# A change to a kernel

A Trainium2 kernel in raw Bass. Each change is traced through the code before it is run; then its result is given, and at the end why.

## The inputs

From the reference program:

~~~python
D_MODEL = 1024
BATCH = 1
SEQ = 256
DEPTH = 1
N_META = 16
D_SSD = D_MODEL
D_CONF = D_MODEL
D_MIX = D_SSD + D_CONF
SSD_HEADDIM = 64
SSD_HEADS = D_SSD // SSD_HEADDIM
SSD_GROUPS = 4
SSD_HPG = SSD_HEADS // SSD_GROUPS
SSD_STATE = 128
SSD_CONV = 4
SSD_CHUNK = 128
D_XBC = D_SSD + 2 * SSD_GROUPS * SSD_STATE
CONF_KERNEL = 31
D_IN = D_SSD + D_XBC + SSD_HEADS + 2 * D_CONF
PEER_HEADS = 8
PEER_NKEYS = 128
PEER_EXPERTS = PEER_NKEYS * PEER_NKEYS
PEER_DKEY = 256
PEER_TOPK = 16
PEER_BLOCK = 256
EPS = 1e-5
DEPTH_2 = 2
CHUNK = 64
Q_BLOCK = 128
N_MIXERS = 3
NEG_INF = -1e30
REL_BUCKETS = 32
REL_MAX_DIST = 128
REL_HEADS = 16
D_FF = 2816
A_HEADS = 8
A_HD = 64
A_VD = 2 * A_HD
B_HEADS = 16
B_Q_RANK = 256
B_KV_RANK = 256
B_VD = 64
IDX_HEADS = 8
IDX_DIM = 64
TOPK_MAX = 256
C_Q_HEADS = 16
C_KV_HEADS = 2
C_GROUP = C_Q_HEADS // C_KV_HEADS
C_HD = 64
WINDOW = 128
WINDOW_CHUNKS = -(-WINDOW // CHUNK)
C_BEHIND = WINDOW_CHUNKS * CHUNK
_drawn_inputs = setup_inputs
def setup_inputs(seed=0):
    out = dict(first_inputs(seed))
    for name, value in second_inputs(seed + 1).items():
        if name != "x":
            out[name + "_2"] = value
    return out
def setup_inputs(seed=0):
    import zlib
    import numpy as np
    out = dict(_drawn_inputs(seed))
    spreads = {}
    factors = {'ssd_D': 2.938, 'conf_ln_b': 2.92, 'b_q_norm_2': 8.0}
    for name, (base, spread) in spreads.items():
        noise = np.random.default_rng([zlib.crc32(name.encode()), seed]).standard_normal(out[name].shape)
        drawn = base * np.exp(spread * noise) if base else spread * noise
        out[name] = __import__('jax').numpy.asarray(drawn.astype(out[name].dtype))
    for name, factor in factors.items():
        out[name] = (out[name] * factor).astype(out[name].dtype)
    return out
~~~

## The kernel

This version passes the check below. Parts that the changes do not touch are left out, as marked.

~~~python
from contextlib import ExitStack
import numpy as np
import concourse.bass as bass
from concourse import mybir
F32 = mybir.dt.float32
F32R = mybir.dt.float32r
BF16 = mybir.dt.bfloat16
U32 = mybir.dt.uint32
ALU = mybir.AluOpType
ACT = mybir.ActivationFunctionType
AX = mybir.AxisListType.X
P = 128
D = 1024
KD = D // P
SEQ = 256
META = 16
T = META + SEQ
RING = 4
FF_CHUNKS = 2816 // P
SLOT = KD * P
PARTS = 2
# ... lines 22 to 38 left out
GATED_AT = HEADS * TILE_W + 4 * T + TILE_W + 3 * REL + HEADS * P + HEADS
PHASES = [
    ("conf", 16, 8, 16, 4), ("xbc", 16, 8, 16, 4), ("z", 8, 8, 8, 4),
    ("mix_out", 16, 8, 8, 2), ("query", 16, 8, 16, 4),
    ("down", 128, 8, 128, 4), ("up", 128, 8, 0, 4),
    ("ffn1_in", 44, 8, 44, 4), ("ffn1_out", 24, 8, 8, 4),
    ("a_in", 24, 8, 24, 4), ("a_out", 8, 8, 8, 4),
    ("ffn2_in", 44, 8, 44, 4), ("ffn2_out", 24, 8, 8, 4),
    ("ffn3_in", 44, 8, 44, 4), ("ffn3_out", 24, 8, 8, 4),
    ("b_in", 16, 8, 48, 4), ("b_out", 8, 8, 8, 4),
    ("ffn4_in", 44, 8, 44, 4), ("ffn4_out", 24, 8, 8, 4),
]
IN_PARTS = {_name: {"mix_out": 0, "a_out": 0, "b_out": 0, "b_in": 4}.get(_name, _units) for _name, _units, *_ in PHASES}
UNIT0, OUT0, UNITS, SPLIT0 = {}, {}, {}, {}
# ... lines 53 to 59 stand in the diff
VEC = {}
_c = 0
for _name, _n in [("norm_mix", 8), ("ssd_w", 64), ("ssd_b", 16), ("ssd_d", 8), ("ssd_norm", 8),
                  ("conf_w", 8 * CONF_TAPS), ("conf_b", 8), ("ln_g", 8), ("ln_b", 8), ("norm_ffn", 8),
                  ("norm_final", 8), ("dt_bias", 1), ("a_log", 1), ("ln_ffn1", 16), ("ln_mix", 16),
                  ("ln_ffn2", 16), ("qk", 2), ("lam", 4), ("subln", 1), ("latent", 4), ("b_q", 2)]:
    VEC[_name] = _c
    _c += _n
N_VEC = _c
CON = {}
_c = 0
for _name, _n in [("ident", P), ("mean_d", P), ("ones", P), ("mean_256", P), ("mean_64", P),
                  ("mean_128", P), ("upper", P), ("later", P), ("causal", P), ("iota", P), ("eps", 2)]:
    CON[_name] = _c
# ... lines 74 to 102 left out
def build(nc, a, out):
    h_spill = nc.dram_tensor("h_spill", (P, KD, SEQ), F32, kind="Internal").ap()
    bias_rows = nc.dram_tensor("bias_rows", (HEADS, P * REL), F32, kind="Internal").ap()
    with ExitStack() as ctx:
        def sb(name, shape, dt=F32):
            return ctx.enter_context(nc.sbuf_tensor(name, shape, dt))
        def sem(name):
            return ctx.enter_context(nc.semaphore(name))
        with nc.sbuf_tensor("router", [P, KD * T], F32) as router:
            pass
        h = sb("h", [P, KD, T])
        hw_hi = sb("hw_hi", [P, KD, T], F32R)
        hw_lo = sb("hw_lo", [P, KD, T], F32R)
        with nc.sbuf_tensor("hots", [P, KD * T], F32) as hots:
            pass
        with nc.sbuf_tensor("hid_parts", [P, 4, SEQ], F32R) as hid_parts:
            pass
# ... lines 120 to 128 stand in the diff
        top_i = sb("top_i", [P, 2, TOPK], U32)
        top_a = sb("top_a", [P, 2, TOPK], U32)
        ps = ctx.enter_context(nc.psum_tensor("ps", [P, 8, 512], F32))
        ident = con[:, CON["ident"]:CON["ident"] + P]
        def C(name, n=P):
            return con[:, CON[name]:CON[name] + n]
        def V(name, j=0, rows=P):
            return vec[0:rows, VEC[name] + j:VEC[name] + j + 1]
        eps = {EPS_1: con[:, CON["eps"]:CON["eps"] + 1], EPS_2: con[:, CON["eps"] + 1:CON["eps"] + 2]}
        class Carve:
            def __init__(self, base, size):
                self.base, self.at, self.size = base, 0, size
            def __call__(self, *shape):
                n = int(np.prod(shape))
                v = self.base[:, self.at:self.at + n]
                self.at += n
                assert self.at <= self.size, (self.at, self.size)
# ... lines 146 to 154 left out
        def at(v, i):
            if isinstance(i, int):
# ... lines 157 to 160 left out
        unit_done = sem("unit_done")
# ... lines 162 to 167 left out
        def chain(eng, step):
            count = [0]
            def link(ins):
                count[0] += 1
                ins.then_inc(step, 1)
                eng.wait_ge(step, count[0])
            return link
        NORM = {n: i for i, n in enumerate(["mix", "peer", "final", "ffn1", "a", "ffn2", "ffn3", "b", "ffn4"])}
        w_heads = sb("w_heads", [P, KD, 8])
        slot_t = sb("slot_t", [P, 3, SEQ])
        with nc.sbuf_tensor("before", [P, GATED_AT], F32):
            with nc.sbuf_tensor("gated_hi", [P, FF_CHUNKS, T], F32R) as gated_hi:
                with nc.sbuf_tensor("gated_lo", [P, FF_CHUNKS, T], F32R) as gated_lo:
                    pass
        big = sb("big", [P, P * SEQ])
# ... lines 183 to 260 left out
        sel_bf = sb("sel_bf", [P, TILE_W], BF16)
# ... lines 262 to 292 left out
            sem(n) for n in ("lat_ready", "lat_sq", "lat_stat", "lat_std", "lat_done")]
        w_turned, idx_mm, relu_done, sel_ready = [
            sem(n) for n in ("w_turned", "idx_mm", "relu_done", "sel_ready")]
        qa_sq, qa_stat, qa_std, qa_ready, vb_copied = [
            sem(n) for n in ("qa_sq", "qa_stat", "qa_std", "qa_ready", "vb_copied")]
        b_logits, b_soft_in, b_exp, b_p_ready, b_turned, b_copied, b_o_mm, b_o_ready, idx_ready = [
            sem(n) for n in ("b_logits", "b_soft_in", "b_exp", "b_p_ready", "b_turned", "b_copied", "b_o_mm", "b_o_ready", "idx_ready")]
        part_mm, score_step = sem("part_mm"), sem("score_step")
        hi_done = sem("hi_done")
        split_done = sem("split_done")
        hid_hi_done, hid_split, h_spilled, h_back, xn_raw, xn_hi, gated_raw, gated_hi_done, hwf_ready = [
            sem(n) for n in ("hid_hi_done", "hid_split", "h_spilled", "h_back", "xn_raw", "xn_hi", "gated_raw", "gated_hi_done", "hwf_ready")]
        u_stored = [sem("u_stored_0"), sem("u_stored_1")]
        def hid_sq(k):
# ... lines 307 to 321 stand in the diff
        def _(sp):
            def load_unit(name, i, s):
                w = a[name]
                m, c = w.shape[2], w.shape[3]
                src = w[i] if isinstance(i, int) else w[bass.ds(i, 1)].rearrange("a p k c -> (a p) k c")
                sp.dma_start(ring[:, s, 0:m * c], src.rearrange("p k c -> p (k c)")).then_inc(slot_loaded[s], 16)
            def stream(name, first=0, last=None):
# ... lines 329 to 335 stand in the diff
            sp.dma_start(vec[:, :], a["vec"]).then_inc(vec_loaded, 16)
            sp.dma_start(con[:, :], a["con"]).then_inc(con_loaded, 16)
            sp.dma_start(w_heads[:, :, :].rearrange("p k c -> p (k c)"), a["w_heads"]).then_inc(con_loaded, 16)
            sp.dma_start(w_dt.rearrange("p k c -> p (k c)"), a["w_dt"]).then_inc(wdt_loaded, 16)
            for s in range(RING):
                load_unit("conf", s, s)
            stream("conf", 1)
            for name in ("xbc", "z", "mix_out"):
                stream(name)
            sp.wait_ge(hw_ready, 8 * NORM["peer"] + 8)
            sp.dma_start(keys_t.rearrange("p k c -> p (k c)"), a["keys"]).then_inc(keys_loaded, 16)
            sp.wait_ge(acc_free, OUT0["mix_out"] + KD)
            sp.dma_start(h_spill, h[:, :, META:T]).then_inc(h_spilled, 16)
            stream("query")
            stream("down")
            stream("up", 0, 1)
            sp.wait_ge(route_turned, 1)
            sp.wait_ge(h_spilled, 16)
            sp.dma_start(h[:, :, META:T], h_spill).then_inc(h_back, 16)
            sp.dma_start(h[:, :, 0:META], a["meta_2"]).then_inc(meta_loaded, 16)
            stream("up", 1)
            sp.wait_ge(y_acc, 1)
            sp.dma_start(mask[:, 0, :], a["mask"]).then_inc(rel_loaded, 16)
            sp.dma_start(onehot[0:BUCKETS, 0, :], a["onehot"]).then_inc(rel_loaded, 16)
            sp.dma_start(rel_w[0:BUCKETS, 0, :], a["rel"]).then_inc(rel_loaded, 16)
            stream("ffn1_in")
            stream("ffn1_out")
            for name in ("a_in", "a_out", "ffn2_in", "ffn2_out", "ffn3_in", "ffn3_out"):
                stream(name)
# ... lines 365 to 371 stand in the diff
            sp.wait_ge(acc_free, OUT0["ffn4_out"] + KD)
            sp.dma_start(out, h[:, :, META:T]).then_inc(stored, 16)
            sp.wait_ge(stored, 16)
        @block.tensor
        def _(pe):
            def acc_bank(b, n):
                return ps[:, b, 0:n]
            def whole(u_it, s, bank_out, rhs, k0=0, start=True, stop=True):
                pe.wait_ge(slot_loaded[s], u_it * 16)
# ... lines 381 to 394 stand in the diff
            def stats(norm, c0, matrix="mean_d"):
                n = NORM[norm]
                for k in range(KD):
                    pe.wait_ge(sq_ready, 8 * n + k + 1)
                    last = nc.tensor.matmul(ps[:, 4, c0:T], C(matrix), sq[:, k, c0:T], start=k == 0, stop=k == KD - 1)
                last.then_inc(stat_ready, 1)
            def bank_wait(name, i, banks):
                o = OUT0[name] + i
                if o >= 4:
                    pe.wait_ge(acc_free, o - banks + 1 if i >= banks else o - 3 if name in ("xbc", "z") else OUT0[name])
# ... lines 405 to 426 stand in the diff
                pe.wait_ge(acc_free, o0)
                with pe.Fori(0, UNITS[name] // RING) as it:
                    for s in range(RING):
                        if s % 2 == 0:
                            pe.wait_ge(acc_free, it * 2 + (o0 + s // 2 - 1))
                        whole(it + (u0 // RING + 1), s, acc_bank(s // 2, n), rhs, k0=KD * (s % 2),
                              start=s % 2 == 0, stop=s % 2 == 1)
            pe.wait_ge(con_loaded, 32)
            stats("mix", 0)
            pe.wait_ge(hwf_ready, 8)
            pe.wait_ge(wdt_loaded, 16)
            for k in range(KD):
                last = nc.tensor.matmul(ps[0:HEADS, 5, 0:T], w_dt[:, k, :], hw_mix[:, k, :], start=k == 0, stop=k == KD - 1)
# ... lines 440 to 528 left out
            for e in range(KD):
                straight("z", e, normed(META), SEQ, banks=2)
# ... lines 531 to 565 left out
            for t in range(2):
                for b in range(4):
                    i = 4 * t + b
                    pe.wait_ge(acc_free, OUT0["query"] + (16 if t else 4 * b + 4))
# ... lines 570 to 576 left out
            loop_8("down", normed(META), SEQ)
# ... lines 578 to 586 left out
                    pe.wait_ge(gated_hid, n - 1)
                for i in range(4):
                    last = nc.tensor.matmul(ps[:, 6 + b, i * P:(i + 1) * P], hot_b[:, 4 * b + i, :],
                                            hot_a[:, 4 * b + i, :], start=True, stop=True)
                last.then_inc(gates_mm, 1)
            gates(0, 0, True)
            gates(1, 1, True)
            with pe.Fori(1, SEQ // 8) as it:
                gates(it * 2, 0, False)
                gates(it * 2 + 1, 1, False)
            pe.wait_ge(acc_free, OUT0["ffn1_in"])
            pe.wait_ge(gated_hid, SEQ // 4)
            for b in range(4):
                nc.tensor.matmul(ps[:, b, :], zeros, bc(zeros, 1, 4), start=True, stop=False, skip_group_check=True)
# ... lines 601 to 611 stand in the diff
            for b in range(4):
                last = nc.tensor.matmul(ps[:, b, :], zeros, bc(zeros, 1, 4), start=False, stop=True, skip_group_check=True)
            last.then_inc(y_acc, 1)
            stats("final", META)
            pe.wait_ge(cols_ready, 1)
            for hd in range(HEADS):
                for half in range(2):
                    if hd >= 1:
                        pe.wait_ge(u_copied, hd)
                    last = nc.tensor.matmul(ps[:, 5 + half, 0:REL // 2], bias_cols[0:BUCKETS, hd, :],
                                            onehot[0:BUCKETS, 0, half * (REL // 2):(half + 1) * (REL // 2)],
                                            start=True, stop=True)
                last.then_inc(u_mm, 1)
            def ffn(f, c0):
                n = NORM[f"ffn{f}"]
# ... lines 627 to 646 left out
            for half in range(2):
                for c, (t0, n) in enumerate(CHUNKS):
                    i = 3 * half + c
                    pe.wait_ge(acc_free, OUT0["a_in"] + 16 + 4 * half + 4)
# ... lines 651 to 655 left out
            def a_logits(i):
# ... lines 657 to 659 left out
                if i == 0:
                    pe.wait_ge(qk_ready, 16)
                    pe.wait_ge(acc_free, OUT0["a_out"])
# ... lines 663 to 704 left out
            for e in range(KD):
                bank_wait("a_out", e, 4)
                u = UNIT0["a_out"] + e
                whole(u // RING + 1, u % RING, acc_bank(e % 4, T), lambda k: o_a[:, k, :])
            ffn(2, 0)
            ffn(3, 0)
            stats("b", 0)
            pe.wait_ge(hw_ready, 8 * NORM["b"])
            for e in range(4):
                straight("b_in", e, normed(0), T)
            u, o = UNIT0["b_in"] + 4, OUT0["b_in"] + 4
            pe.wait_ge(acc_free, o - 3)
            pe.wait_ge(slot_loaded[u % RING], (u // RING + 1) * 16)
            parts = (hw_hi[:, :, :].bitcast(F32), hw_lo[:, :, :].bitcast(F32))
            for k in range(KD):
                for i, x in enumerate(parts):
                    nc.tensor.matmul(ps[:, 0, 0:T], ring[:, u % RING, k * P:(k + 1) * P], x[:, k, :], start=k + i == 0, stop=k + i == KD)
            pe.wait_ge(acc_free, o - 2)
# ... lines 723 to 729 stand in the diff
                    pe.wait_ge(lat_std, 1)
                for k in range(2):
                    last = nc.tensor.matmul(ps[:, 4, 0:T], C("mean_256"), sq[:, 2 * i + k, :], start=k == 0, stop=k == 1)
                last.then_inc(lat_stat, 1)
            pe.wait_ge(lat_sq, 5)
            pe.wait_ge(lat_std, 2)
            nc.tensor.matmul(ps[:, 4, 0:T], C("mean_64"), sq[:, 4, :], start=True, stop=True).then_inc(lat_stat, 1)
            pe.wait_ge(acc_free, OUT0["b_in"] + 6)
            for t in range(2):
                last = nc.tensor.transpose(ps[:, 5, t * 8:(t + 1) * 8], w_idx[0:8, 0, t * P:(t + 1) * P], ident[0:8, 0:8])
            last.then_inc(w_turned, 1)
            pe.wait_ge(lat_done, 2)
            def up_q(j):
                u = UNIT0["b_in"] + 5 + j
                pe.wait_ge(slot_loaded[u % RING], (u // RING + 1) * 16)
                for b in range(4):
                    o = OUT0["b_in"] + 6 + 4 * j + b
                    pe.wait_ge(acc_free, o - 3)
                    for k in range(2):
                        c0 = (2 * b + k) * P
                        last = nc.tensor.matmul(ps[:, (b + 2) % 4, 0:SEQ], ring[:, u % RING, c0:c0 + P], lat[:, k, META:T],
# ... lines 751 to 757 stand in the diff
            for i in range(8):
                p0 = 64 * (i % 2)
                if i >= 2:
                    pe.wait_ge(relu_done, i - 1)
                q, k = q_idx[p0:p0 + 64, i // 2, :], k_idx[p0:p0 + 64, 0, :]
                b = 6 + i % 2
                nc.tensor.matmul(ps[:, b, 0:TILE_1], q[:, 0:P], k[:, 0:TILE_1], start=True, stop=True)
                nc.tensor.matmul(ps[:, b, TILE_1:TILE_W], q[:, P:SEQ], k, start=True, stop=True).then_inc(idx_mm, 1)
            def q_stat(hd):
                pe.wait_ge(qa_sq, 2 * hd + 2)
                if hd >= 1:
                    pe.wait_ge(qa_std, hd)
                else:
                    pe.wait_ge(lat_std, 3)
# ... lines 772 to 774 left out
            for j in range(1, 10):
                if j < 9:
                    up_q(j)
                if j >= 2:
                    q_stat(2 * (j - 2))
                    q_stat(2 * (j - 2) + 1)
            u = UNIT0["b_in"] + 14
            for k in range(2):
                pe.wait_ge(slot_loaded[(u + k) % RING], ((u + k) // RING + 1) * 16)
            for c, (t0, n) in enumerate(CHUNKS):
                for half in range(2):
                    o = OUT0["b_in"] + 42 + 2 * c + half
                    pe.wait_ge(acc_free, o - 3)
                    for k in range(2):
# ... lines 789 to 795 stand in the diff
                if hd == 0:
                    pe.wait_ge(sel_ready, 1)
                    pe.wait_ge(qa_ready, 2 * HEADS)
                    pe.wait_ge(acc_free, OUT0["b_out"])
                if hd >= 4:
                    pe.wait_ge(b_soft_in, hd - 3)
                b = hd % 4
                for t, (c0, n) in enumerate(((0, TILE_1), (TILE_1, T))):
                    for k in range(2):
                        nc.tensor.matmul(ps[:, b, c0:c0 + n], q_abs[:, 2 * hd + k, t * P:(t + 1) * P], lat[:, 2 + k, 0:n],
                                         start=k == 0, stop=False)
                    last = nc.tensor.matmul(ps[:, b, c0:c0 + n], ident_bf[:, :], sel_bf[:, c0:c0 + n], start=False, stop=True)
                last.then_inc(b_logits, 1)
            def b_value(hd):
# ... lines 810 to 812 left out
                else:
                    pe.wait_ge(acc_free, OUT0["b_out"])
# ... lines 815 to 829 left out
                nc.tensor.matmul(o[:, P:SEQ], v_b[:, 2, e], pb_1[:, hd % 2, SEQ:SEQ + P], start=False, stop=True).then_inc(b_o_mm, 1)
            b_logit(0)
            for hd in range(1, HEADS):
                b_logit(hd)
                b_value(hd - 1)
            b_value(HEADS - 1)
            pe.wait_ge(b_o_ready, KD)
            for e in range(KD):
                bank_wait("b_out", e, 4)
                u = UNIT0["b_out"] + e
                whole(u // RING + 1, u % RING, acc_bank(e % 4, SEQ), lambda k: o_b[:, k, :])
            ffn(4, META)
        @block.vector
        def _(dve):
# ... lines 844 to 853 stand in the diff
                dve.wait_ge(std_ready, n + 1)
                V_.reciprocal(rstd[:, c0:T], std[:, c0:T]).then_inc(rstd_ready, 1)
                dve.wait_ge(rstd_ready, n + 1)
            def gain(base, k, c0):
                g = vec[:, base + k:base + k + 1]
                link(V_.tensor_scalar(hw_hi[:, k, c0:T], h[:, k, c0:T], g, None, ALU.mult))
                V_.scalar_tensor_tensor(hw_lo[:, k, c0:T], h[:, k, c0:T], g, hw_hi[:, k, c0:T].bitcast(F32),
                                        ALU.mult, ALU.subtract).then_inc(hw_ready, 1)
# ... lines 862 to 873 stand in the diff
            def add_three(name, base, c0):
# ... lines 875 to 881 stand in the diff
                        low(name, e + 2)
                    if e % 3 == 2 and base is not None:
                        dve.wait_ge(acc_free, OUT0[name] + j + 1)
                        gain(base, j, c0)
            def add_single(name, base, c0):
                for j in range(KD):
                    V_.tensor_tensor(h[:, j, c0:T], result(name, j, T - c0), h[:, j, c0:T], ALU.add).then_inc(acc_free, 1)
                    dve.wait_ge(acc_free, OUT0[name] + j + 1)
                    gain(base, j, c0)
            dve.wait_ge(h_loaded, 32)
            dve.wait_ge(vec_loaded, 16)
            for k in range(KD):
                V_.tensor_scalar(hw_mix[:, k, :], h[:, k, :], V("norm_mix", k), None, ALU.mult).then_inc(hwf_ready, 1)
# ... lines 895 to 916 left out
            def conv_taps(task):
                j, part = task // 4, task % 4
                if part == 0:
                    link(V_.tensor_scalar(conf[:, j, :], glu[:, j, META:META + SEQ], V("conf_w", j * CONF_TAPS),
                                          V("conf_b", j), ALU.mult, ALU.add))
                for k in range(max(1, 8 * part), min(CONF_TAPS, 8 * part + 8)):
# ... lines 923 to 937 left out
            def xbc_event(i):
                s = i % 4
                V_.tensor_tensor(raw[:, s, SSD_TAPS - 1:], result("xbc", i, T), rstd[:, :], ALU.mult).then_inc(acc_free, 1)
                dve.wait_ge(acc_free, OUT0["xbc"] + i + 1)
# ... lines 942 to 1082 left out
            def step(ins):
                link(ins)
                results[0] += 1
                if results[0] % 7 == 0:
                    low("down", ahead[0])
# ... lines 1088 to 1110 left out
            while ahead[0] % RING != 2:
                low("down", ahead[0])
                ahead[0] += 1
            with dve.Fori(ahead[0] // RING, UNITS["down"] // RING) as it:
                for s in range(RING):
                    low("down", s + 2, it)
# ... lines 1117 to 1125 left out
            def column(row, tok):
                if isinstance(tok, int):
# ... lines 1128 to 1135 left out
            def gate_hidden(n, tok, b):
                dve.wait_ge(gates_mm, n + 1)
                v = (hid[:, :, tok:tok + 4] if isinstance(tok, int) else hid[:, :, bass.ds(tok, 4)]).rearrange("p i t -> p t i")
                V_.tensor_tensor(v, v, ps[:, 6 + b, :].rearrange("p (t i) -> p t i", t=4), ALU.mult).then_inc(gated_hid, 1)
            one_hots(0, 0)
            dve.wait_ge(acc_free, OUT0["up"])
# ... lines 1142 to 1150 left out
            def hidden_low(it, c):
                dve.wait_ge(hid_hi_done, it * 4 + (c + 1))
                b = c % PARTS
# ... lines 1154 to 1157 left out
            with dve.Fori(0, UNITS["up"] // RING - 1) as it:
                for s in range(RING):
                    low("up", s + 2, it)
                    hidden_low(it, s + 2)
            for s in range(UNITS["up"] - RING, UNITS["up"]):
                low("up", s + 2)
                if s + 2 < UNITS["up"]:
# ... lines 1165 to 1167 left out
            for j in range(KD):
                V_.tensor_tensor(h[:, j, META:T], ps[:, j // 2, (j % 2) * SEQ:(j % 2 + 1) * SEQ], h[:, j, META:T],
                                 ALU.add).then_inc(h_ready, 1)
            invert("final", META)
            dve.wait_ge(meta_loaded, 16)
            for j in range(KD):
                V_.scalar_tensor_tensor(h[:, j, META:T], h[:, j, META:T], V("norm_final", j), rstd[:, META:T],
                                        ALU.mult, ALU.mult).then_inc(h_ready, 1)
            dve.wait_ge(rel_loaded, 48)
            V_.tensor_copy(bias_cols[0:BUCKETS, :, :], bc(rel_w[0:BUCKETS, 0, :], 2, P)).then_inc(cols_ready, 1)
            dve.wait_ge(h_ready, 16)
            for k in range(KD):
                gain(VEC["ln_ffn1"], k, 0)
            def ffn(f, c0, base):
# ... lines 1182 to 1192 stand in the diff
                        if s % 2:
                            n = g0 + p + 1
                            dve.wait_ge(acc_free, it * 4 + (OUT0[name] + s + 1))
                            dve.wait_ge(silu_ready, it * 2 + n)
                            V_.tensor_tensor(up_a[:, p, c0:T], up_a[:, p, c0:T], up_b[:, p, c0:T],
                                             ALU.mult).then_inc(gated_raw, 1)
                            dve.wait_ge(gated_raw, it * 2 + n)
                            hi = at(gated_hi, it * 2 + p)[:, c0:T]
                            V_.tensor_copy(hi, up_a[:, p, c0:T]).then_inc(gated_hi_done, 1)
                            dve.wait_ge(gated_hi_done, it * 2 + n)
                            V_.tensor_tensor(at(gated_lo, it * 2 + p)[:, c0:T], up_a[:, p, c0:T], hi.bitcast(F32),
                                             ALU.subtract).then_inc(gated_ready, 1)
                add_three(f"ffn{f}_out", base, c0)
            ffn(1, 0, VEC["ln_mix"])
# ... lines 1207 to 1216 left out
            for e in range(16):
# ... lines 1218 to 1220 left out
                if e == 0:
                    dve.wait_ge(acc_free, OUT0["a_in"] + 16)
# ... lines 1223 to 1273 left out
            copy_o(7)
            for i in range(KD):
                dve.wait_ge(o_std, i + 1)
                link(V_.reciprocal(q_a[:, i, :], q_a[:, i, :]))
                if i == 0:
                    dve.wait_ge(o_copied, 8)
                V_.scalar_tensor_tensor(o_a[:, i, :], o_a[:, i, :], sm[:, 5:6], q_a[:, i, :], ALU.mult, ALU.mult).then_inc(o_ready, 1)
            add_single("a_out", VEC["ln_ffn2"], 0)
            first_lows("ffn2_in")
            ffn(2, 0, VEC["ln_ffn1"] + KD)
            ffn(3, 0, VEC["ln_mix"] + KD)
            invert("b", 0)
            o0 = OUT0["b_in"]
            for e in range(4):
# ... lines 1288 to 1294 stand in the diff
            link(V_.tensor_scalar(g_b[:, 0, :], vec[:, VEC["b_q"]:VEC["b_q"] + 2], 1 / 16, None, ALU.mult))
            for i, (r, parts) in enumerate(((relu[:, 0, 0:T], (0, 1)), (relu[:, 1, 0:T], (2, 3)))):
                dve.wait_ge(lat_std, i + 1)
                link(V_.reciprocal(r, r))
                if i == 0:
                    dve.wait_ge(acc_free, o0 + 6)
                for k in parts:
                    V_.scalar_tensor_tensor(lat[:, k, :], lat[:, k, :], V("latent", k), r, ALU.mult, ALU.mult).then_inc(lat_done, 1)
            dve.wait_ge(lat_std, 3)
            link(V_.reciprocal(sel[:, 0, 0:T], sel[:, 0, 0:T]))
            V_.tensor_tensor(k_idx[:, 0, :], k_idx[:, 0, :], sel[:, 0, 0:T], ALU.mult).then_inc(lat_done, 1)
            dve.wait_ge(w_turned, 1)
            link(V_.tensor_copy(w_tok.rearrange("p t n -> p (t n)"), ps[:, 5, 0:16]))
            def query_result(j, b):
# ... lines 1309 to 1315 stand in the diff
                query_result(0, b)
            TILES = ((0, TILE_1), (TILE_1, TILE_W))
            for i in range(8):
                dve.wait_ge(relu_done, i + 1)
                for t, (a0, a1) in enumerate(TILES):
                    if i == 0:
                        ins = V_.tensor_scalar(sel[:, 0, a0:a1], relu[:, 0, a0:a1], w_tok[:, t, 0:1], None, ALU.mult)
                    else:
                        ins = V_.scalar_tensor_tensor(sel[:, 0, a0:a1], relu[:, i % 2, a0:a1], w_tok[:, t, i:i + 1],
                                                      sel[:, 0, a0:a1], ALU.mult, ALU.add)
                ins.then_inc(score_step, 1)
                dve.wait_ge(score_step, i + 1)
            def norm_heads(hd):
                dve.wait_ge(qa_std, hd + 1)
                r = soft_b[:, hd % 2, 0:SEQ]
                link(V_.reciprocal(r, r))
                for k in range(2):
                    x = q_abs[:, 2 * hd + k, :]
                    V_.scalar_tensor_tensor(x, x, g_b[:, 0, k:k + 1], r, ALU.mult, ALU.mult).then_inc(qa_ready, 1)
            for j in range(1, 9):
                for b in range(4):
                    query_result(j, b)
                if j >= 2:
                    norm_heads(2 * (j - 2))
                    norm_heads(2 * (j - 2) + 1)
            norm_heads(14)
            norm_heads(15)
            for c, (t0, n) in enumerate(CHUNKS):
                for half in range(2):
                    i = 2 * c + half
# ... lines 1346 to 1352 stand in the diff
                for t, (a0, a1) in enumerate(TILES):
                    link(V_.max(top8[:, 0, 8 * t:8 * t + 8], sel[:, 0, a0:a1]))
                for t, (a0, a1) in enumerate(TILES):
                    link(V_.match_replace(sel[:, 0, a0:a1], top8[:, 0, 8 * t:8 * t + 8], sel[:, 0, a0:a1], TAKEN))
            V_.tensor_scalar(sel_bf[:, :], sel[:, 0, :], TAKEN / 2, NEG, ALU.is_gt, ALU.mult).then_inc(sel_ready, 1)
            sb_ = small_b[:, 0, :]
            def b_start(hd):
                dve.wait_ge(b_logits, hd + 1)
                if hd >= 2:
                    dve.wait_ge(b_turned, 2 * (hd - 1))
                c = 8 * (hd % 2)
                for t, (a0, a1) in enumerate(TILES):
                    ins = V_.tensor_tensor_reduce(soft_b[:, hd % 2, a0:a1], ps[:, hd % 4, a0:a1], bias[:, hd, a0:a1],
                                                  1.0, TAKEN, ALU.add, ALU.max, sb_[:, c + t:c + t + 1])
# ... lines 1367 to 1391 left out
        def _(act):
# ... lines 1393 to 1417 left out
            def conf_sigmoid(j):
                act.wait_ge(acc_free, OUT0["conf"] + 2 * j + 2)
# ... lines 1420 to 1440 left out
            def z_silu(e):
                act.wait_ge(acc_free, OUT0["z"] + e + 1)
# ... lines 1443 to 1449 left out
            for e in range(8):
# ... lines 1451 to 1453 left out
                if e < 2:
                    n = CHUNKS[e][1]
                    act.wait_ge(turned, 3 * e + 3)
                    A_(b_tok[0:n, e, :], ps[0:n, 7, :], ACT.Copy).then_inc(btok_done, 1)
# ... lines 1458 to 1474 left out
                act.wait_ge(ln_in, k + 1)
                A_(mix[:, KD + k, :], conf[:, k, :], ACT.Silu, bias=V("ln_b", k), scale=V("ln_g", k)).then_inc(mix_ready, 1)
            high("query", 0)
            high("query", 1)
            squares("peer", META, acc_free, OUT0["mix_out"])
            root("peer", META, EPS_1)
            for e in range(16):
                high("query", e + 2)
            for i in range(8):
                t, b = i // 4, i % 4
                act.wait_ge(s_mm, i + 1)
                A_(scores[:, t, 4 * b:4 * b + 4, :].rearrange("p j k -> p (j k)"), ps[:, 5 + i % 2, :], ACT.Copy).then_inc(s_done, 1)
            def hidden(first, last):
# ... lines 1488 to 1494 stand in the diff
            g = gate.rearrange("p t k -> p (t k)")
            A_(g, g, ACT.Exp).then_inc(gate_exp, 1)
# ... lines 1497 to 1503 stand in the diff
            hidden_high(0, 1)
            with act.Fori(0, UNITS["up"] // RING - 1) as it:
                for s in range(RING):
                    high("up", s + 2, it)
                    hidden_high(it, s + 2)
            for s in range(UNITS["up"] - RING, UNITS["up"]):
                high("up", s + 2)
                if s + 2 < UNITS["up"]:
                    hidden_high(0, s + 2)
            squares("final", META, h_ready, 0)
            root("final", META, EPS_1)
            for hd in range(HEADS):
                act.wait_ge(u_mm, hd + 1)
                if hd >= 2:
                    act.wait_ge(u_stored[hd % 2], 16 * (hd // 2))
                A_(u_rows[:, hd % 2, 0:REL // 2], ps[:, 5, 0:REL // 2], ACT.Copy)
                A_(u_rows[:, hd % 2, REL // 2:REL], ps[:, 6, 0:REL // 2], ACT.Copy).then_inc(u_copied, 1)
# ... lines 1521 to 1528 left out
            def ffn(f, c0):
                root(f"ffn{f}", c0, EPS_2)
                o0 = OUT0[f"ffn{f}_in"]
                with act.Fori(0, FF_CHUNKS // 2) as it:
                    for s in range(RING):
                        high(f"ffn{f}_in", s + 2, it)
                        if s % 2 == 0:
                            p = s // 2
                            act.wait_ge(acc_free, it * 4 + (o0 + 2 * p + 1))
                            A_(up_a[:, p, c0:T], up_a[:, p, c0:T], ACT.Silu).then_inc(silu_ready, 1)
                name = f"ffn{f}_out"
                for e in range(UNITS[name]):
                    if f < 4 or e + 2 < UNITS[name]:
                        high(name, e + 2)
                    if e % 3 == 2 and f < 4:
                        j = e // 3
                        act.wait_ge(acc_free, OUT0[name] + j + 1)
# ... lines 1546 to 1548 left out
            for e in range(8):
                high("a_in", e + 2)
                act.wait_ge(acc_free, OUT0["a_in"] + e + 1)
# ... lines 1552 to 1554 left out
            for i in range(8, 24):
# ... lines 1556 to 1560 left out
                if i < 16:
                    act.wait_ge(acc_free, OUT0["a_in"] + i + 1)
# ... lines 1563 to 1567 left out
            for half in range(2):
                for c, (t0, n) in enumerate(CHUNKS):
                    i = 3 * half + c
                    act.wait_ge(v_turned, i + 1)
                    A_(v_tok[0:n, c, half * 512:(half + 1) * 512], ps[0:n, 5 + i % 2, :], ACT.Copy).then_inc(v_copied, 1)
# ... lines 1573 to 1581 left out
            def a_copy(hd):
                act.wait_ge(p_turned, 2 * hd + 1)
                A_(p_t0[0:META, hd % 2, :], ps[0:META, 4, 0:T], ACT.Copy).then_inc(p_copied, 1)
                act.wait_ge(p_turned, 2 * hd + 2)
                A_(p_t1[:, hd % 2, :], ps[:, 5, 0:SEQ + P], ACT.Copy).then_inc(p_copied, 1)
# ... lines 1587 to 1600 left out
            squares("ffn2", 0, acc_free, OUT0["a_out"])
# ... lines 1602 to 1604 left out
            for e in range(5):
                if e + 2 < IN_PARTS["b_in"]:
                    high("b_in", e + 2)
                act.wait_ge(acc_free, OUT0["b_in"] + e + 1)
# ... lines 1609 to 1622 left out
            for j in range(1, 10):
                if j < 9:
                    for b in range(4):
                        act.wait_ge(acc_free, OUT0["b_in"] + 6 + 4 * j + b + 1)
# ... lines 1627 to 1640 left out
            def b_copy(hd):
                act.wait_ge(b_turned, 2 * hd + 1)
                A_(pb_0[0:META, hd % 2, :], ps[0:META, 4, 0:SEQ], ACT.Copy).then_inc(b_copied, 1)
                act.wait_ge(b_turned, 2 * hd + 2)
                A_(pb_1[:, hd % 2, :], ps[:, 5, 0:SEQ + P], ACT.Copy).then_inc(b_copied, 1)
# ... lines 1646 to 1652 left out
            squares("ffn4", META, acc_free, OUT0["b_out"])
# ... lines 1654 to 1696 left out
def layout(i):
# ... lines 1698 to 1712 left out
    a["down"] = f["peer_w_down"][0].reshape(P, P, KD, P).transpose(0, 3, 2, 1)
    a["up"] = f["peer_w_up"][0].reshape(P, P, KD, P)
# ... lines 1715 to 1753 left out
~~~

## The check

Each version is built for the chip and then run in the instruction-level simulator with its race detector on. The run must end, and the outputs must be finite and agree with the reference within bounds. A version can fail by a data race, a semaphore race, a deadlock, NaN or inf, wrong values, a read of memory that it has not written, or a refusal by the build. The simulator fills memory that was never written with NaN and refuses most reads of bytes that still belong to an earlier tile. The race detector takes semaphore waits and drains, with what follows from them, as order. Queue order serves between TensorE's matmuls and transposes, except in the row-tile case below; on another engine it does not order a compute instruction's write after an earlier compute instruction's read, whatever the distance. It also counts as data races, when nothing orders them, two engines on one PSUM bank and 32-partition quadrant, reads included; two matmuls from different row tiles of one tiling mode into one bank and quadrant; and two Pool instructions in which different Q7 cores both read or both write the same 16 partitions, the cores being counted from each operand's start partition. A wait on an engine's compute instruction covers its earlier compute instructions. Most reads of SBUF or PSUM bytes last written under another tensor's name are refused, padding included.

## Change 1, to the kernel above

~~~diff
--- before.py
+++ after.py
@@ -53,7 +53,7 @@
 _u = _o = _v = 0
 for _name, _units, _m, _outs, _nb in PHASES:
     UNIT0[_name], OUT0[_name], UNITS[_name], SPLIT0[_name] = _u, _o, _units, _v
-    assert _u % RING == 0 and _v % PARTS == 0
+    assert _u % RING == 0
     _u += _units
     _o += _outs
     _v += IN_PARTS[_name]
@@ -120,9 +120,10 @@
         sq = sb("sq", [P, KD, T])
         rstd = sb("rstd", [P, T])
         std = sb("std", [P, T])
+        with nc.sbuf_tensor("ring_lo", [P, RING, SLOT], F32R) as ring_lo:
+            pass
         ring = sb("ring", [P, RING, SLOT])
-        w_hi = sb("w_hi", [P, PARTS, SLOT], F32R)
-        w_lo = sb("w_lo", [P, PARTS, SLOT], F32R)
+        w_hi = sb("w_hi", [P, RING, SLOT], F32R)
         con = sb("con", [P, N_CON])
         vec = sb("vec", [P, N_VEC])
         ident_bf = sb("ident_bf", [P, P], BF16)
@@ -307,15 +308,13 @@
             return glu[:, k, 0:SEQ]
         block = ctx.enter_context(nc.Block())
         def part_high(eng, name, it, c):
-            u, v = UNIT0[name] + c, SPLIT0[name] + c
+            u = UNIT0[name] + c
             eng.wait_ge(slot_loaded[u % RING], (it + (u // RING + 1)) * 16)
-            if not (isinstance(it, int) and it * 4 + v < PARTS):
-                eng.wait_ge(unit_done, it * 4 + (v - 1))
-            nc.scalar.activation(w_hi[:, v % PARTS, :], ring[:, u % RING, :], ACT.Copy).then_inc(hi_done, 1)
+            nc.scalar.activation(w_hi[:, u % RING, :], ring[:, u % RING, :], ACT.Copy).then_inc(hi_done, 1)
         def part_low(eng, name, it, c):
             u, v = UNIT0[name] + c, SPLIT0[name] + c
             eng.wait_ge(hi_done, it * 4 + (v + 1))
-            eng.tensor_tensor(w_lo[:, v % PARTS, :], ring[:, u % RING, :], w_hi[:, v % PARTS, :].bitcast(F32),
+            eng.tensor_tensor(ring_lo[:, u % RING, :], ring[:, u % RING, :], w_hi[:, u % RING, :].bitcast(F32),
                               ALU.subtract).then_inc(split_done, 1)
         CHUNKS = [(0, META), (META, P), (META + P, P)]
         @block.sync
@@ -329,7 +328,7 @@
                 u0, n = UNIT0[name], UNITS[name]
                 with sp.Fori(first, last or n // RING) as it:
                     for s in range(RING):
-                        sp.wait_ge(split_done, it * RING + (u0 + s - RING + 1))
+                        sp.wait_ge(unit_done, it * RING + (u0 + s - RING + 1))
                         load_unit(name, it * RING + s, s)
             sp.dma_start(h[:, :, META:T], a["x"]).then_inc(h_loaded, 16)
             sp.dma_start(h[:, :, 0:META], a["meta"]).then_inc(h_loaded, 16)
@@ -365,7 +364,7 @@
             for i, (part, n) in enumerate([(p, k) for p, n in (("b_lat", 4), ("b_idx", 1), ("b_uq", 9), ("b_uv", 2))
                                            for k in range(n)]):
                 u = UNIT0["b_in"] + i
-                sp.wait_ge(split_done, u - RING + 1)
+                sp.wait_ge(unit_done, u - RING + 1)
                 load_unit(part, n, u % RING)
             for name in ("b_out", "ffn4_in", "ffn4_out"):
                 stream(name)
@@ -381,14 +380,14 @@
                 for k in range(KD):
                     last = nc.tensor.matmul(bank_out, ring[:, s, k * P:(k + 1) * P], rhs(k0 + k),
                                             start=start and k == 0, stop=stop and k == KD - 1)
-                last.then_inc(split_done, 1)
+                last.then_inc(unit_done, 1)
             def split(units, b, bank_out, hi, lo, m=KD, k0=0, start=True, stop=True):
                 pe.wait_ge(split_done, units)
                 for k in range(m):
                     w = slice(k * P, (k + 1) * P)
                     nc.tensor.matmul(bank_out, w_hi[:, b, w], hi(k0 + k), start=start and k == 0, stop=False)
                     nc.tensor.matmul(bank_out, w_hi[:, b, w], lo(k0 + k), start=False, stop=False)
-                    last = nc.tensor.matmul(bank_out, w_lo[:, b, w], hi(k0 + k), start=False, stop=stop and k == m - 1)
+                    last = nc.tensor.matmul(bank_out, ring_lo[:, b, w], hi(k0 + k), start=False, stop=stop and k == m - 1)
                 last.then_inc(unit_done, 1)
             def normed(c0, c1=T):
                 return lambda k: hw_hi[:, k, c0:c1], lambda k: hw_lo[:, k, c0:c1]
@@ -405,22 +404,22 @@
             def straight(name, i, parts, n, banks=4):
                 bank_wait(name, i, banks)
                 u = UNIT0[name] + i
-                split(u + 1, u % PARTS, acc_bank(i % banks, n), *parts)
+                split(SPLIT0[name] + i + 1, u % RING, acc_bank(i % banks, n), *parts)
             def loop_8(name, parts, n):
-                u0, o0 = UNIT0[name], OUT0[name]
+                u0, o0 = SPLIT0[name], OUT0[name]
                 pe.wait_ge(acc_free, o0)
                 with pe.Fori(0, UNITS[name] // RING) as it:
                     for s in range(RING):
                         pe.wait_ge(acc_free, it * 4 + (o0 + s - 3))
-                        split(it * 4 + (u0 + s + 1), s % PARTS, acc_bank(s, n), *parts)
+                        split(it * 4 + (u0 + s + 1), s, acc_bank(s, n), *parts)
             def loop_3(name, parts, n):
-                u0, o0 = UNIT0[name], OUT0[name]
+                u0, o0 = SPLIT0[name], OUT0[name]
                 pe.wait_ge(acc_free, o0)
                 with pe.Fori(0, UNITS[name] // 12) as it:
                     for s in range(12):
                         if s % 3 == 0:
                             pe.wait_ge(acc_free, it * 4 + (o0 + s // 3 - 3))
-                        split(it * 12 + (u0 + s + 1), s % PARTS, acc_bank(s // 3, n), *parts,
+                        split(it * 12 + (u0 + s + 1), s % RING, acc_bank(s // 3, n), *parts,
                               m=(KD, KD, FF_CHUNKS - 2 * KD)[s % 3], k0=KD * (s % 3), start=s % 3 == 0, stop=s % 3 == 2)
             def loop_pair(name, rhs, n):
                 u0, o0 = UNIT0[name], OUT0[name]
@@ -601,11 +600,11 @@
             with pe.Fori(0, UNITS["up"] // RING) as it:
                 for s in range(RING):
                     b = s % PARTS
-                    pe.wait_ge(split_done, it * 4 + (UNIT0["up"] + s + 1))
+                    pe.wait_ge(split_done, it * 4 + (SPLIT0["up"] + s + 1))
                     pe.wait_ge(hid_split, it * 4 + (s + 1))
                     for j in range(KD):
                         w = slice(j * P, (j + 1) * P)
-                        for weight, part in ((w_hi, b), (w_hi, 2 + b), (w_lo, b)):
+                        for weight, part in ((w_hi, b), (w_hi, 2 + b), (ring_lo, b)):
                             last = nc.tensor.matmul(ps[:, j // 2, (j % 2) * SEQ:(j % 2 + 1) * SEQ], weight[:, b, w],
                                                     hid_parts[:, part, :], start=False, stop=False, skip_group_check=True)
                     last.then_inc(unit_done, 1)
@@ -723,7 +722,7 @@
             for k in range(KD):
                 for i, x in enumerate(parts):
                     last = nc.tensor.matmul(ps[0:8, 1, 0:SEQ], w_heads[:, k, :], x[:, k, META:T], start=k + i == 0, stop=k + i == KD)
-            last.then_inc(split_done, 1)
+            last.then_inc(unit_done, 1)
             for i in range(2):
                 pe.wait_ge(lat_sq, 2 * i + 2)
                 if i:
@@ -751,7 +750,7 @@
                                                 start=k == 0, stop=k == 1)
                     if b < 3:
                         last.then_inc(part_mm, 1)
-                last.then_inc(split_done, 1)
+                last.then_inc(unit_done, 1)
             up_q(0)
             pe.wait_ge(lat_done, 5)
             pe.wait_ge(acc_free, OUT0["b_in"] + 10)
@@ -789,7 +788,7 @@
                         last = nc.tensor.matmul(ps[0:n, (2 + 2 * c + half) % 4, :], lat[:, 2 + k, t0:t0 + n],
                                                 ring[:, (u + k) % RING, half * 512:(half + 1) * 512], start=k == 0, stop=k == 1)
                     if (c, half) == (2, 1):
-                        last.then_inc(split_done, 2)
+                        last.then_inc(unit_done, 2)
                     else:
                         last.then_inc(part_mm, 1)
             def b_logit(hd):
@@ -844,10 +843,7 @@
             link = chain(dve, dve_step)
             V_ = nc.vector
             def result(name, i, n, banks=4):
-                if IN_PARTS[name] > i:
-                    dve.wait_ge(unit_done, SPLIT0[name] + i + 1)
-                else:
-                    dve.wait_ge(split_done, UNIT0[name] + i + 1)
+                dve.wait_ge(unit_done, UNIT0[name] + i + 1)
                 return ps[:, i % banks, 0:n]
             def invert(norm, c0):
                 n = NORM[norm]
@@ -862,12 +858,11 @@
             def low(name, c, it=0):
                 part_low(V_, name, it, c)
             def first_lows(name):
-                dve.wait_ge(split_done, UNIT0[name])
                 low(name, 0)
                 low(name, 1)
             def add_pair(name, base, c0):
                 for j in range(KD):
-                    dve.wait_ge(split_done, UNIT0[name] + 2 * j + 2)
+                    dve.wait_ge(unit_done, UNIT0[name] + 2 * j + 2)
                     V_.tensor_tensor(h[:, j, c0:T], ps[:, j % 2, 0:T - c0], h[:, j, c0:T], ALU.add).then_inc(acc_free, 1)
                     dve.wait_ge(acc_free, OUT0[name] + j + 1)
                     gain(base, j, c0)
@@ -875,7 +870,7 @@
                 for e in range(UNITS[name]):
                     j = e // 3
                     if e % 3 == 2:
-                        dve.wait_ge(unit_done, SPLIT0[name] + e + 1)
+                        dve.wait_ge(unit_done, UNIT0[name] + e + 1)
                         V_.scalar_tensor_tensor(h[:, j, c0:T], ps[:, j % 4, 0:T - c0], 0.5, h[:, j, c0:T],
                                                 ALU.mult, ALU.add).then_inc(acc_free, 1)
                     if base is not None or e + 2 < UNITS[name]:
@@ -1182,11 +1177,11 @@
                 g0 = FF_CHUNKS * (f - 1)
                 invert(f"ffn{f}", c0)
                 name = f"ffn{f}_in"
-                v0 = SPLIT0[name]
+                u0 = UNIT0[name]
                 with dve.Fori(0, FF_CHUNKS // 2) as it:
                     for s in range(RING):
                         p = s // 2
-                        dve.wait_ge(unit_done, it * 4 + (v0 + s + 1))
+                        dve.wait_ge(unit_done, it * 4 + (u0 + s + 1))
                         V_.tensor_tensor((up_a, up_b)[s % 2][:, p, c0:T], ps[:, s, 0:T - c0], rstd[:, c0:T],
                                          ALU.mult).then_inc(acc_free, 1)
                         low(name, s + 2, it)
@@ -1288,7 +1283,7 @@
                 V_.tensor_tensor(lat[:, e, :], result("b_in", e, T), rstd[:, :], ALU.mult).then_inc(acc_free, 1)
                 if e + 2 < IN_PARTS["b_in"]:
                     low("b_in", e + 2)
-            dve.wait_ge(split_done, UNIT0["b_in"] + 5)
+            dve.wait_ge(unit_done, UNIT0["b_in"] + 5)
             V_.tensor_tensor(k_idx[:, 0, :], ps[:, 0, 0:T], rstd[:, :], ALU.mult).then_inc(acc_free, 1)
             V_.scalar_tensor_tensor(w_idx[0:8, 0, :], ps[0:8, 1, 0:SEQ], 8.0 ** -0.5, rstd[0:8, META:T],
                                     ALU.mult, ALU.mult).then_inc(acc_free, 1)
@@ -1309,7 +1304,7 @@
                 if b < 3:
                     dve.wait_ge(part_mm, 3 * j + b + 1)
                 else:
-                    dve.wait_ge(split_done, UNIT0["b_in"] + 6 + j)
+                    dve.wait_ge(unit_done, UNIT0["b_in"] + 6 + j)
                 dst = q_idx[:, b, :] if j == 0 else q_abs[:, 4 * (j - 1) + b, :]
                 V_.tensor_copy(dst, ps[:, (b + 2) % 4, 0:SEQ]).then_inc(acc_free, 1)
             for b in range(4):
@@ -1346,7 +1341,7 @@
                     if i < 5:
                         dve.wait_ge(part_mm, 27 + i + 1)
                     else:
-                        dve.wait_ge(split_done, UNIT0["b_in"] + 16)
+                        dve.wait_ge(unit_done, UNIT0["b_in"] + 16)
                     V_.tensor_copy(v_b[0:n, c, half * 512:(half + 1) * 512], ps[0:n, (2 + i) % 4, :]).then_inc(acc_free, 1)
             link(V_.tensor_tensor(sel[:, 0, :], sel[:, 0, :], mask[:, 0, :], ALU.add))
             for r in range(DSA_ROUNDS):
@@ -1488,7 +1483,7 @@
                 with act.Fori(first, last) as it:
                     for s in range(RING):
                         high("down", s + 2, it)
-                        act.wait_ge(unit_done, it * RING + (SPLIT0["down"] + s + 1))
+                        act.wait_ge(unit_done, it * RING + (UNIT0["down"] + s + 1))
                         A_(at(hid, it * RING + s), ps[:, s, 0:SEQ], ACT.Gelu).then_inc(acc_free, 1)
             hidden(0, SAFE)
             act.wait_ge(gate_in, 1)
@@ -1497,7 +1492,7 @@
             hidden(SAFE, P // RING)
             def hidden_high(it, c):
                 if not (isinstance(it, int) and it * 4 + c < PARTS):
-                    act.wait_ge(unit_done, it * 4 + (SPLIT0["up"] + c - 1))
+                    act.wait_ge(unit_done, it * 4 + (UNIT0["up"] + c - 1))
                 A_(hid_parts[:, c % PARTS, :], at(hid, it * 4 + c), ACT.Copy).then_inc(hid_hi_done, 1)
             act.wait_ge(gated_hid, SEQ // 4)
             hidden_high(0, 0)
~~~

### Trace

1. Hunks in order.
- Phase table: the `_v % PARTS` assertion goes; `_u % RING` stays.
- Buffers: `ring_lo` [P, 4, SLOT] F32R is opened and closed just before `ring`, `w_hi` grows from 2 to 4 slots, and `w_lo` goes.
- `part_high`: index `u % RING`, and the `unit_done` wait is dropped. `part_low` writes `ring_lo[:, u % RING]`.
- `stream` and the b_in loads wait on `unit_done` in place of `split_done`.
- `whole`, the b_in index, `up_q` and v matmuls increment `unit_done`. `split` reads `ring_lo`.
- `straight`, `loop_8`, `loop_3`: counts from `SPLIT0`, slots modulo RING.
- up loop: only the `split_done` count changes and `w_lo` becomes `ring_lo`; `b = s % PARTS` is a context line.
- DVE and ACT: `result`, `add_pair`, `add_three`, ffn, b_in, hidden and `hidden_high` wait on `unit_done` by `UNIT0`; `first_lows` loses a wait.

2. Space. A slot is KD*P*4 = 4096 B. `w_hi` gains 8192 B and `w_lo` gives back 8192 B. `ring_lo` closes before `ring` opens with the same 16384 B, so it takes no extra space and lies on the same bytes as `ring`. The total is unchanged.

3. Does the shared name break an ordinary split unit? DMA writes `ring[:, s]`. ACT reads it into `w_hi`, then `part_low` waits `hi_done`, reads `ring` and writes `ring_lo` at the same elements, and PE reads `ring_lo` after `split_done`. The last writer's name matches the read, provided that PE uses the unit's own slot. For `whole` units `ring` is loaded and read as `ring`. This holds.

4. Does dropping the `unit_done` wait in `part_high` expose `w_hi`? Unit u needs `slot_loaded[u % 4]` at u//4 + 1. SP issues that load after `unit_done` >= u - 3, so units 0 to u-4 are done. Unit 4 overwrites slot 0 after `unit_done` >= 1; unit 7 overwrites slot 3 after >= 4. The order passes through SP and the DMA to ACT, and on to `part_low` by `hi_done`. It closes if each unit is read in slot u % 4.

5. Are the counts consistent? `split_done` now comes from the lows only, one per split unit, and `unit_done` from PE, one per unit. `result("b_in", e)` waits UNIT0+e+1, and the last wait is UNIT0+16. SPLIT0 counts skip mix_out, a_out, b_out and 12 of b_in, and `straight`, `loop_8` and `loop_3` start from SPLIT0. `first_lows` no longer needs the mixed count, since no PE instruction raises `split_done`.

6. Could the later ring release deadlock? At the end of down, ACT runs `high("down", s + 2)` at s=2, which is up unit 0. Its load needs down units to 124 done. ACT has already waited for 124 at s=0. At s=3 up unit 1 needs 125 done, which was waited for at s=1. In the ffn loops DVE waits for unit s and then does low s+2, whose load needs unit s-2. There is no cycle in the printed lines. The omitted lines 531 to 565 and 1088 to 1110 cannot be checked.

7. Slots in the rewritten loops. `loop_8` passes s, and UNIT0 % 4 == 0, so s is u % 4. `loop_3` passes `s % RING` over 12 units per trip, and 12 % 4 = 0. `straight` passes `u % RING`. All match the writers.

8. Slots in the up loop. From unit 2 on the writers are `high("up", s + 2)` and `low("up", s + 2)`, into slots 2, 3, 0, 1... The reader has `b = s % PARTS`, with PARTS = 2, and `weight[:, b, w]` for `w_hi` and `ring_lo`. `hid_parts` is rightly indexed by b and 2+b: hi parts of c % 2. The weights are another matter. Unit 0 reads slot 0, unit 1 slot 1, unit 2 slot 0 and unit 3 slot 1. Units 2 and 3 were split into slots 2 and 3. The middle trip it=16 does the same: units 66 and 67 read slots 0 and 1. On the last trip units 126 and 127 do so too. Half of the up products therefore use another unit's weights.

9. Is anything ordering those misplaced reads against the next writers of slot 0? Let U = UNIT0["up"]. SP in `stream("up", 1)` waits `unit_done` >= U + 1, met when up unit 0 ends, and then issues the DMA of unit 4 into `ring[:, 0]`. PE unit 2 reads `ring_lo[:, 0]`, the same bytes. Its waits are `split_done` >= SPLIT0+3 and `hid_split` >= 3. The first needs low of unit 2, the second `hidden_high(0, 2)`, which waits only `unit_done` >= U+1. Neither waits for the DMA of unit 4, and SP does not wait for unit 2, whose end would be U+3. So the DMA write and the PE read overlap with no order either way.

10. A second pair on the same slot: ACT at it=0, s=2 runs `high("up", 4)` into `w_hi[:, 0]` after `slot_loaded[0]`. The preceding `hidden_high(0, 3)` waits `unit_done` >= U+2, unit 1 done. PE unit 2 reads `w_hi[:, 0]`. Nothing puts that ACT write after unit 2. DVE's `ring_lo[:, 0]` write for unit 4 is likewise unordered with the PE read, since `hidden_low(it, 3)` precedes it and needs only `hid_hi_done`.

11. Could it show first as a refused read? If the DMA lands before PE's unit 2, `ring_lo[:, 0]` holds bytes last written as `ring`, which the check would refuse; the unordered pair is present at the same access. If PE comes first, the DMA write is the second half of the race. The race holds on every schedule, the stale name only on some. Wrong values would show only in the final comparison.

12. The remaining places close: `hidden_high` waits U + c - 1, unit c-2 done, before reusing `hid_parts[c % 2]`. Weighing: the up loop keeps a two-slot index on four-slot buffers. The forecast is a data race on ring slot 0 (and `w_hi` slot 0) between up unit 2's matmuls and unit 4's load and split. A refused read is the nearest alternative, and wrong values lie behind both.

Verdict before the run: it fails with a data race (chance of passing: 2 in 100).

### Result

The version failed with a data race.

~~~text
RaceCondition: Single-core race (core 0)
READ(ring_lo) without proper synchronization with prior op WRITE(ring) that updates slot_loaded_0 to 832, but this READ only waited on slot_loaded_0 >= 816. The prior op is SDMA packets on HWDGE queue of SP (qSPDynamicHW) engines 0,1,2,3,4,5,6,7,8,9,10,11,12,13,14,15 (#214 on engine 0).
Prior Instruction I-379 :  SP DMACopy out=[dt.float32@ring_set:[[4096, 128], [1, 1024]], R64[SP_bcreg0_lo:SP_bcreg0_hi]] in=[dt.float32@in_up_dram_set:R[SP_tmp_377][[1024, 128], [1, 1024]], R64[SP_bcreg0_lo:SP_bcreg0_hi]] queue=qSPDynamicHW mode=Copy oob_is_err=True cce_op=AluOpType.bypass single_packet=False ant_dge_precooked=True  update:S[slot_loaded_0]+=16
Current Instruction I-3095 :  PE Matmult out=[dt.float32@ps_set:[[4096, 128], [1, 256]]] in=[dt.float32r@hid_parts_set:[[1024, 128], [1, 256]], dt.float32r@ring_lo_set:[[4096, 128], [1, 128]]] start_tensor_calc=False stop_tensor_calc=False tile_size=(128, 128) tile_position=(0, 0) 
~~~

## Trying a fix

Steps 8 and 9 found this. `UNIT0["up"]` is 200, so `slot_loaded_0` at 816 is up unit 0 and 832 is unit 4, whose DMA writes `ring[:, 0]`. Up unit 2 reads `ring_lo[:, 0]` through `weight[:, b, w]`. The weights need slot `s`, while `hid_parts` keeps `b`.

~~~diff
--- before.py
+++ after.py
@@ -606,5 +606,5 @@
                         w = slice(j * P, (j + 1) * P)
                         for weight, part in ((w_hi, b), (w_hi, 2 + b), (ring_lo, b)):
-                            last = nc.tensor.matmul(ps[:, j // 2, (j % 2) * SEQ:(j % 2 + 1) * SEQ], weight[:, b, w],
+                            last = nc.tensor.matmul(ps[:, j // 2, (j % 2) * SEQ:(j % 2 + 1) * SEQ], weight[:, s, w],
                                                     hid_parts[:, part, :], start=False, stop=False, skip_group_check=True)
                     last.then_inc(unit_done, 1)
~~~

`UNIT0["up"]` is a multiple of 4, so `s` is the slot that ACT and DVE filled. Its next load waits for that unit's own `unit_done`, which also orders the later writes of `w_hi` and `ring_lo`. No count or space total moves, and `hid_parts` still has its two-slot guard. The remaining risk is a second fault in left-out lines, such as a load narrower than a slot leaving `ring_lo` bytes, or a wait on an old count. A pass is likely. Chance of passing: 89 in 100.

The patched version passed the check.

The pass confirms the slot index: each up unit now reads the slot that its own parts fill, and `hid_parts` keeps its two-slot index. The patch cures the fault, adds no wait and gives up no part of the change. The forecast's worry over left-out lines did not come true in the simulator. No printed line needs the same mend. The patched version was not run on a chip.

## Why change 1 failed

The deciding rule is the check's: two accesses to the same bytes, one by a DMA and one by a compute instruction, at least one of them a write, need an order from semaphore waits or drains and what follows from them. Before the change, the writers used `v % PARTS`, which matched `b`. `w_lo` had its own bytes, so no load into `ring` could touch them, and `part_high` waited on `unit_done` before it reused a slot.

A chip would be harmed: units 2 and 3 of each trip multiply by weights that are not theirs, whatever the timing. The Trainium skill's architecture overview also calls unsynced concurrent access to the same memory a real hazard.

The trace in hindsight. Steps 8 and 9 decided it, and both hold.

Step 10's claim that the `hidden_low` before the DVE write "needs only `hid_hi_done`" rested on left-out lines of `hidden_low`. Step 6 left the omitted stretches of code open; the patched version's pass settles the deadlock doubt for the simulator. The patched version also removes step 10's `w_hi` race and step 8's wrong weights, since both come from the same index. The refused read of step 11 did not come first.

To carry over. When split buffers grow from two slots to the ring's four, check every reader's slot index, including ones in context lines that share an index with a buffer still double-buffered. Compare each with the writer's index and with the wait that frees that slot.
